# Expert phase: semaphores that start with a credit, shifted wait counts, and a shorter wait chain in the token gather

A Trainium2 kernel in raw Bass, reviewed for correctness before it was run.

## The reference

~~~python
import math
import jax, jax.numpy as jnp
from jax import lax
import numpy as np
D_MODEL = 1024
BATCH = 1
SEQ = 128
DEPTH = 2
DEC_BATCH = 1
DEC_SEQ = 512
PAST_LEN = 128
GRID_W = 64
N_HEADS = 8
N_KV = 2
HEAD_DIM = 64
GQA = N_HEADS // N_KV
WINDOW = 128
BLOCK = 128
ATT_SCALE = HEAD_DIM ** -0.5
ROPE_BASE = 10000.0
ROPE_PAIRS = HEAD_DIM // 4
DN_HEADS = 4
DK = 128
DV = 128
DN_CONV = 5
CHUNK = 64
N_DIR = 2
ATT_Q = N_HEADS * HEAD_DIM
ATT_KV = N_KV * HEAD_DIM
DN_QK = DN_HEADS * DK
DN_V = DN_HEADS * DV
DN_CONV_CH = 2 * DN_QK + DN_V
MIX_WIDTH = ATT_Q + DN_V
IN_DIM = ATT_Q + 2 * ATT_KV + DN_CONV_CH + DN_V + 2 * N_DIR * DN_HEADS
SPLIT_POINTS = (ATT_Q, ATT_Q + ATT_KV, ATT_Q + 2 * ATT_KV, ATT_Q + 2 * ATT_KV + DN_CONV_CH,
                ATT_Q + 2 * ATT_KV + DN_CONV_CH + DN_V,
                ATT_Q + 2 * ATT_KV + DN_CONV_CH + DN_V + N_DIR * DN_HEADS)
N_EXPERTS = 16
N_GROUPS = 4
EXPERTS_PER_GROUP = N_EXPERTS // N_GROUPS
TOP_K = 2
D_FF = 512
EPS = 1e-6
kernel_name = "hybrid_swa_gdn_grouped_moe_diffusion_step"
def rms_norm(x, gain):
    xf = x.astype(jnp.float32)
    y = xf * lax.rsqrt(jnp.mean(xf * xf, axis=-1, keepdims=True) + EPS) * gain.astype(jnp.float32)
    return y.astype(x.dtype)
def l2_normalize(x):
    xf = x.astype(jnp.float32)
    return xf * lax.rsqrt(jnp.sum(xf * xf, axis=-1, keepdims=True) + EPS)
def modulation(cond, w_ada_l, b_ada_l):
    m = jnp.einsum('nd,de->ne', cond, w_ada_l.astype(jnp.float32)) + b_ada_l.astype(jnp.float32)
    return jnp.split(m[:, None, :], 6, axis=-1)
def adaln(x, gain, shift, scale):
    return (rms_norm(x, gain).astype(jnp.float32) * (1.0 + scale) + shift).astype(x.dtype)
def residual(x, gate, out):
    return x + (gate * out.astype(jnp.float32)).astype(x.dtype)
def axial_rope_tables(n_tokens):
    rows = n_tokens // GRID_W
    pos = jnp.arange(rows * GRID_W)
    row = (pos // GRID_W).astype(jnp.float32)
    col = (pos % GRID_W).astype(jnp.float32)
    inv = ROPE_BASE ** (-jnp.arange(ROPE_PAIRS, dtype=jnp.float32) / ROPE_PAIRS)
    ang = jnp.stack([row[:, None] * inv, col[:, None] * inv], axis=1)
    return jnp.cos(ang), jnp.sin(ang)
def apply_rope(x, cos, sin):
    B, L, H, _ = x.shape
    xr = x.astype(jnp.float32).reshape(B, L, H, 2, 2, ROPE_PAIRS)
    x0, x1 = xr[..., 0, :], xr[..., 1, :]
    c = cos[None, :, None]
    s = sin[None, :, None]
    out = jnp.stack([x0 * c - x1 * s, x0 * s + x1 * c], axis=-2)
    return out.reshape(B, L, H, HEAD_DIM).astype(x.dtype)
def centred_conv(x, w):
    L = x.shape[1]
    pad = (DN_CONV - 1) // 2
    xp = jnp.pad(x, ((0, 0), (pad, pad), (0, 0)))
    out = xp[:, 0:L] * w[0]
    for i in range(1, DN_CONV):
        out = out + xp[:, i:i + L] * w[i]
    return out
def mixer_inputs(h, w_in, conv_w, a_log, dt_bias, q_gain, k_gain):
    B, L, _ = h.shape
    p = jnp.einsum('bld,de->ble', h, w_in)
    qa, ka, va, qkvd, z, a, bt = jnp.split(p, SPLIT_POINTS, axis=-1)
    qa = rms_norm(qa.reshape(B, L, N_HEADS, HEAD_DIM), q_gain)
    ka = rms_norm(ka.reshape(B, L, N_KV, HEAD_DIM), k_gain)
    va = va.reshape(B, L, N_KV, HEAD_DIM)
    qkvd = jax.nn.silu(centred_conv(qkvd, conv_w))
    qd, kd, vd = jnp.split(qkvd, (DN_QK, 2 * DN_QK), axis=-1)
    qd = l2_normalize(qd.reshape(B, L, DN_HEADS, DK)) * (DK ** -0.5)
    kd = l2_normalize(kd.reshape(B, L, DN_HEADS, DK))
    vd = vd.reshape(B, L, DN_HEADS, DV).astype(jnp.float32)
    a = a.reshape(B, L, N_DIR, DN_HEADS).astype(jnp.float32)
    bt = bt.reshape(B, L, N_DIR, DN_HEADS).astype(jnp.float32)
    g = -jnp.exp(a_log.astype(jnp.float32)) * jax.nn.softplus(a + dt_bias.astype(jnp.float32))
    beta = jax.nn.sigmoid(bt)
    return qa, ka, va, qd, kd, vd, g, beta, z
def gated_delta_chunked(q, k, v, g, beta, s0):
    B, L, H, _ = q.shape
    n = L // CHUNK
    def blocks(t):
        t = t.astype(jnp.float32).reshape((B, n, CHUNK, H) + t.shape[3:])
        return jnp.moveaxis(t, 3, 1)
    q, k, v, g, beta = blocks(q), blocks(k), blocks(v), blocks(g), blocks(beta)
    gc = jnp.cumsum(g, axis=-1)
    causal = jnp.tril(jnp.ones((CHUNK, CHUNK), dtype=bool))
    strict = jnp.tril(jnp.ones((CHUNK, CHUNK), dtype=bool), -1)
    decay = jnp.exp(jnp.where(causal, gc[..., :, None] - gc[..., None, :], -jnp.inf))
    kb = k * beta[..., None]
    a_mat = jnp.where(strict, jnp.einsum('bhnik,bhnjk->bhnij', kb, k) * decay, 0.0)
    rhs = jnp.concatenate([v * beta[..., None], kb * jnp.exp(gc)[..., None]], axis=-1)
    sol = lax.linalg.triangular_solve(a_mat + jnp.eye(CHUNK, dtype=jnp.float32), rhs,
                                      left_side=True, lower=True, unit_diagonal=True)
    u0, w = sol[..., :DV], sol[..., DV:]
    qk = jnp.where(causal, jnp.einsum('bhnik,bhnjk->bhnij', q, k) * decay, 0.0)
    q_dec = q * jnp.exp(gc)[..., None]
    k_dec = k * jnp.exp(gc[..., -1:] - gc)[..., None]
    g_tot = jnp.exp(gc[..., -1])
    def step(S, xs):
        u0_c, w_c, qk_c, qd_c, kd_c, gt_c = xs
        u = u0_c - jnp.einsum('bhck,bhkv->bhcv', w_c, S)
        o = jnp.einsum('bhck,bhkv->bhcv', qd_c, S) + jnp.einsum('bhij,bhjv->bhiv', qk_c, u)
        S = S * gt_c[..., None, None] + jnp.einsum('bhck,bhcv->bhkv', kd_c, u)
        return S, o
    xs = (jnp.moveaxis(u0, 2, 0), jnp.moveaxis(w, 2, 0), jnp.moveaxis(qk, 2, 0),
          jnp.moveaxis(q_dec, 2, 0), jnp.moveaxis(k_dec, 2, 0), jnp.moveaxis(g_tot, 2, 0))
    s_final, o = lax.scan(step, s0.astype(jnp.float32), xs)
    o = jnp.moveaxis(jnp.moveaxis(o, 0, 2), 1, 3).reshape(B, L, H, DV)
    return o, s_final
def gdn_bidirectional(q, k, v, g, beta, s0):
    o_f, s_f = gated_delta_chunked(q, k, v, g[:, :, 0], beta[:, :, 0], s0[:, 0])
    flip = lambda t: jnp.flip(t, axis=1)
    o_b, s_b = gated_delta_chunked(flip(q), flip(k), flip(v), flip(g[:, :, 1]), flip(beta[:, :, 1]), s0[:, 1])
    return o_f + flip(o_b), jnp.stack([s_f, s_b], axis=1)
def gated_head_norm(o, z, gain):
    B, L = o.shape[:2]
    y = rms_norm(o, gain) * jax.nn.silu(z.reshape(B, L, DN_HEADS, DV).astype(jnp.float32))
    return y.reshape(B, L, DN_V).astype(z.dtype)
def sink_logits(sink, shape):
    return jnp.broadcast_to(sink.astype(jnp.float32).reshape(N_KV, GQA)[:, :, None, None],
                            shape[:-1] + (1,))
def context_attention(q, k, v, sink):
    B, L = q.shape[:2]
    qg = q.reshape(B, L, N_KV, GQA, HEAD_DIM)
    s = jnp.einsum('bqkgd,bskd->bkgqs', qg, k).astype(jnp.float32) * ATT_SCALE
    p = jax.nn.softmax(jnp.concatenate([s, sink_logits(sink, s.shape)], axis=-1), axis=-1)[..., :L]
    o = jnp.einsum('bkgqs,bskd->bqkgd', p.astype(v.dtype), v)
    return o.reshape(B, L, ATT_Q)
def banded_attention(q, k, v, k_ctx, v_ctx, sink):
    B, L = q.shape[:2]
    nb = L // BLOCK
    n_ctx = k_ctx.shape[1]
    qb = q.reshape(B, nb, BLOCK, N_KV, GQA, HEAD_DIM)
    def windows(t):
        tp = jnp.pad(t, ((0, 0), (BLOCK, BLOCK), (0, 0), (0, 0))).reshape(B, nb + 2, BLOCK, N_KV, HEAD_DIM)
        return jnp.concatenate([tp[:, :-2], tp[:, 1:-1], tp[:, 2:]], axis=2)
    kw, vw = windows(k), windows(v)
    s_loc = jnp.einsum('bnqkgd,bnskd->bnkgqs', qb, kw).astype(jnp.float32) * ATT_SCALE
    qi = jnp.arange(BLOCK)[:, None]
    kj = jnp.arange(3 * BLOCK)[None, :]
    key_pos = jnp.arange(nb)[:, None, None] * BLOCK - BLOCK + kj
    valid = (jnp.abs(kj - BLOCK - qi) <= WINDOW) & (key_pos >= 0) & (key_pos < L)
    s_loc = jnp.where(valid[None, :, None, None], s_loc, -jnp.inf)
    s_ctx = jnp.einsum('bnqkgd,bskd->bnkgqs', qb, k_ctx).astype(jnp.float32) * ATT_SCALE
    s = jnp.concatenate([s_loc, s_ctx, sink_logits(sink, s_loc.shape)], axis=-1)
    p = jax.nn.softmax(s, axis=-1).astype(v.dtype)
    n_loc = 3 * BLOCK
    o = (jnp.einsum('bnkgqs,bnskd->bnqkgd', p[..., :n_loc], vw)
         + jnp.einsum('bnkgqs,bskd->bnqkgd', p[..., n_loc:n_loc + n_ctx], v_ctx))
    return o.reshape(B, L, ATT_Q)
def context_mixer(h, w_in, conv_w, a_log, dt_bias, q_gain, k_gain, sink, o_gain, w_out):
    qa, ka, va, qd, kd, vd, g, beta, z = mixer_inputs(h, w_in, conv_w, a_log, dt_bias, q_gain, k_gain)
    att = context_attention(qa, ka, va, sink)
    s0 = jnp.zeros((h.shape[0], N_DIR, DN_HEADS, DK, DV), jnp.float32)
    o_dn, s_ctx = gdn_bidirectional(qd, kd, vd, g, beta, s0)
    dn = gated_head_norm(o_dn, z, o_gain)
    out = jnp.einsum('blm,md->bld', jnp.concatenate([att, dn.astype(att.dtype)], axis=-1), w_out)
    return out, ka, va, s_ctx
def latent_mixer(h, k_ctx, v_ctx, s0, cos, sin, w_in, conv_w, a_log, dt_bias, q_gain, k_gain, sink, o_gain, w_out):
    qa, ka, va, qd, kd, vd, g, beta, z = mixer_inputs(h, w_in, conv_w, a_log, dt_bias, q_gain, k_gain)
    qa = apply_rope(qa, cos, sin)
    ka = apply_rope(ka, cos, sin)
    att = banded_attention(qa, ka, va, k_ctx.astype(qa.dtype), v_ctx.astype(va.dtype), sink)
    o_dn, _ = gdn_bidirectional(qd, kd, vd, g, beta, s0)
    dn = gated_head_norm(o_dn, z, o_gain)
    return jnp.einsum('blm,md->bld', jnp.concatenate([att, dn.astype(att.dtype)], axis=-1), w_out)
def routed_moe(h, router_w, router_bias, w_gate, w_up, w_down):
    B, L, D = h.shape
    t = h.reshape(B * L, D)
    scores = jax.nn.sigmoid(jnp.einsum('td,de->te', t, router_w).astype(jnp.float32))
    biased = (scores + router_bias.astype(jnp.float32)).reshape(-1, N_GROUPS, EXPERTS_PER_GROUP)
    group_score = lax.top_k(biased, TOP_K)[0].sum(-1)
    _, g_idx = lax.top_k(group_score, 1)
    in_group = jnp.take_along_axis(biased, g_idx[:, :, None], axis=1)[:, 0]
    _, e_local = lax.top_k(in_group, TOP_K)
    e_idx = g_idx * EXPERTS_PER_GROUP + e_local
    gate = jnp.take_along_axis(scores, e_idx, axis=1)
    gate = gate / jnp.sum(gate, axis=-1, keepdims=True)
    flat_e = e_idx.reshape(-1)
    order = jnp.argsort(flat_e)
    tok = order // TOP_K
    sizes = jnp.bincount(flat_e, length=N_EXPERTS).astype(jnp.int32)
    xs = t[tok].astype(w_gate.dtype)
    hid = jax.nn.silu(lax.ragged_dot(xs, w_gate, sizes)) * lax.ragged_dot(xs, w_up, sizes)
    y = lax.ragged_dot(hid, w_down, sizes)
    y = y * gate.reshape(-1)[order][:, None].astype(y.dtype)
    return jnp.zeros((B * L, D), y.dtype).at[tok].add(y).reshape(B, L, D)
def setup_inputs(seed: int = 0) -> dict:
    key = jax.random.key(seed)
    ks = jax.random.split(key, 26)
    f32 = jnp.float32
    def nrm(k, shape, s):
        return jax.random.normal(k, shape, f32) * s
    def gain(k, shape):
        return 1.0 + 0.02 * jax.random.normal(k, shape, f32)
    dt = jnp.exp(jax.random.uniform(ks[14], (DEPTH, N_DIR, DN_HEADS), f32, math.log(1e-3), math.log(1e-1)))
    return {
        "x_prompt": nrm(ks[0], (BATCH, SEQ, D_MODEL), 1.0),
        "x_sample": nrm(ks[1], (DEC_BATCH, DEC_SEQ, D_MODEL), 1.0),
        "cache_k": nrm(ks[2], (DEC_BATCH, DEPTH, PAST_LEN, N_KV, HEAD_DIM), 1.0),
        "cache_v": nrm(ks[3], (DEC_BATCH, DEPTH, PAST_LEN, N_KV, HEAD_DIM), 1.0),
        "state_dn": nrm(ks[4], (DEC_BATCH, DEPTH, N_DIR, DN_HEADS, DK, DV), DK ** -0.5),
        "c": nrm(ks[5], (DEC_BATCH, D_MODEL), 1.0),
        "c_ctx": nrm(ks[6], (D_MODEL,), 1.0),
        "w_ada": nrm(ks[7], (DEPTH, D_MODEL, 6 * D_MODEL), 0.5 * D_MODEL ** -0.5),
        "b_ada": nrm(ks[8], (DEPTH, 6 * D_MODEL), 0.02),
        "norm_attn": gain(ks[9], (DEPTH, D_MODEL)),
        "norm_ffn": gain(ks[10], (DEPTH, D_MODEL)),
        "w_in": nrm(ks[11], (DEPTH, D_MODEL, IN_DIM), D_MODEL ** -0.5),
        "conv_w": nrm(ks[12], (DEPTH, DN_CONV, DN_CONV_CH), DN_CONV ** -0.5),
        "a_log": jnp.log(jax.random.uniform(ks[13], (DEPTH, N_DIR, DN_HEADS), f32, 1.0, 16.0)),
        "dt_bias": dt + jnp.log(-jnp.expm1(-dt)),
        "q_norm": gain(ks[15], (DEPTH, HEAD_DIM)),
        "k_norm": gain(ks[16], (DEPTH, HEAD_DIM)),
        "sink": nrm(ks[17], (DEPTH, N_HEADS), 0.5),
        "o_norm": gain(ks[18], (DEPTH, DV)),
        "w_out": nrm(ks[19], (DEPTH, MIX_WIDTH, D_MODEL), MIX_WIDTH ** -0.5),
        "router_w": nrm(ks[20], (D_MODEL, N_EXPERTS), D_MODEL ** -0.5),
        "router_bias": nrm(ks[21], (N_EXPERTS,), 0.01),
        "w_gate": nrm(ks[22], (DEPTH, N_EXPERTS, D_MODEL, D_FF), D_MODEL ** -0.5),
        "w_up": nrm(ks[23], (DEPTH, N_EXPERTS, D_MODEL, D_FF), D_MODEL ** -0.5),
        "w_down": nrm(ks[24], (DEPTH, N_EXPERTS, D_FF, D_MODEL), D_FF ** -0.5),
    }
def reference(x_prompt, x_sample, cache_k, cache_v, state_dn, c, c_ctx, w_ada, b_ada, norm_attn, norm_ffn,
              w_in, conv_w, a_log, dt_bias, q_norm, k_norm, sink, o_norm, w_out, router_w, router_bias,
              w_gate, w_up, w_down):
    cond_ctx = jax.nn.silu(c_ctx.astype(jnp.float32))[None, :]
    cond_lat = jax.nn.silu(c.astype(jnp.float32))
    cos, sin = axial_rope_tables(x_sample.shape[1])
    xp, xs = x_prompt, x_sample
    k_list, v_list, s_list = [], [], []
    for l in range(DEPTH):
        mix_w = (w_in[l], conv_w[l], a_log[l], dt_bias[l], q_norm[l], k_norm[l], sink[l], o_norm[l], w_out[l])
        moe_w = (router_w, router_bias, w_gate[l], w_up[l], w_down[l])
        sh1, sc1, gt1, sh2, sc2, gt2 = modulation(cond_ctx, w_ada[l], b_ada[l])
        mix, k_c, v_c, s_c = context_mixer(adaln(xp, norm_attn[l], sh1, sc1), *mix_w)
        xp = residual(xp, gt1, mix)
        xp = residual(xp, gt2, routed_moe(adaln(xp, norm_ffn[l], sh2, sc2), *moe_w))
        k_list.append(k_c)
        v_list.append(v_c)
        s_list.append(s_c)
        sh1, sc1, gt1, sh2, sc2, gt2 = modulation(cond_lat, w_ada[l], b_ada[l])
        mix = latent_mixer(adaln(xs, norm_attn[l], sh1, sc1), cache_k[:, l], cache_v[:, l], state_dn[:, l],
                           cos, sin, *mix_w)
        xs = residual(xs, gt1, mix)
        xs = residual(xs, gt2, routed_moe(adaln(xs, norm_ffn[l], sh2, sc2), *moe_w))
    new_k = jnp.stack(k_list, axis=1)
    new_v = jnp.stack(v_list, axis=1)
    new_state = jnp.stack(s_list, axis=1)
    return (xp, xs, new_k, new_v, new_state)
_drawn_inputs = setup_inputs
def setup_inputs(seed=0):
    import zlib
    import numpy as np
    out = dict(_drawn_inputs(seed))
    spreads = {}
    factors = {'q_norm': 8.0,
     'k_norm': 2.762,
     'sink': 8.0,
     'o_norm': 3.459,
     'cache_k': 8.0,
     'cache_v': 8.0}
    for name, (base, spread) in spreads.items():
        noise = np.random.default_rng([zlib.crc32(name.encode()), seed]).standard_normal(out[name].shape)
        drawn = base * np.exp(spread * noise) if base else spread * noise
        out[name] = __import__('jax').numpy.asarray(drawn.astype(out[name].dtype))
    for name, factor in factors.items():
        out[name] = (out[name] * factor).astype(out[name].dtype)
    return out
~~~

## The kernel before

This version passed the check below.

Parts that the change does not touch are left out, as marked.

~~~python
from contextlib import ExitStack
import concourse.bass as bass
from concourse import mybir
import numpy as np
ALU = mybir.AluOpType
ACT = mybir.ActivationFunctionType
AX = mybir.AxisListType
F32 = mybir.dt.float32
I32 = mybir.dt.int32
P = 128
D = 1024
KD = D // P
DEPTH = 2
SEQ, DEC_SEQ, PAST = 128, 512, 128
NT = (SEQ + DEC_SEQ) // P
T = NT * P
GRID_W = 64
NH, NKV, HD = 8, 2, 64
GQA = NH // NKV
NDIR, DH, DK = 2, 4, 128
NCONV = 5
CONV_CH = 3 * DH * DK
CT = CONV_CH // P
ATT_Q, ATT_KV = NH * HD, NKV * HD
DNV = DH * DK
# ... lines 26 to 28 left out
IN_DIM = AB0 + 2 * NDIR * DH
NE, NG, EPG = 16, 4, 4
FF = 512
KF = FF // P
EPS = 1e-6
ATT_SCALE = HD ** -0.5
ROPE_BASE, PAIRS = 10000.0, HD // 4
LEVELS = [2, 4, 8, 16, 32, 64]
MAXC = 2 * T // P + NE - 1
BIG = 1e30
LINE = 2 + SEQ + 4 + DEC_SEQ + 2
OUTL = LINE - 4
LAT = SEQ + 4
# ... lines 42 to 69 left out
class Phase:
    def __init__(self, nc, ctx, name):
        self.nc, self.ctx, self.name, self.sems, self.soft = nc, ctx, name, [], []
    def sb(self, name, shape, dt=F32):
        return self.ctx.enter_context(self.nc.sbuf_tensor(f"{self.name}_{name}", shape, dt))
    def sem(self, name):
        s = self.ctx.enter_context(self.nc.semaphore(f"{self.name}_{name}"))
# ... lines 77 to 147 left out
def modulation_phase(nc, l, A, G):
    NGRP = 6 * D // 512
    with ExitStack() as ctx:
        ph = Phase(nc, ctx, "modulation")
        RS = 3
# ... lines 153 to 198 left out
class Adaln:
# ... lines 200 to 217 left out
    def act_stats(self, act):
        G = self.G
# ... lines 220 to 261 left out
def projection_phase(nc, l, A, G):
    with ExitStack() as ctx:
# ... lines 264 to 266 left out
        RS = 2
# ... lines 268 to 278 left out
        RB = [4, 5, 6, 7]
# ... lines 280 to 375 left out
def delta_prep_phase(nc, l, A, G, M):
    with ExitStack() as ctx:
# ... lines 378 to 383 left out
        NQK = 2 * DH
# ... lines 385 to 495 left out
def attention_phase(nc, l, A, G, M):
    QK = NH + NKV
    with ExitStack() as ctx:
# ... lines 499 to 522 left out
        NGR = len(groups)
# ... lines 524 to 531 left out
        with nc.Block() as block:
# ... lines 533 to 546 left out
            def _(dve):
# ... lines 548 to 582 left out
                def stat(i):
                    t, hp, run, cx = groups[i]
                    b, nk = i % 2, (len(run) + len(cx)) * P
                    S = G.ps[:, 2 * b:2 * b + 2, :]
# ... lines 587 to 707 left out
def delta_phase(nc, l, A, G, M):
    LV = len(LEVELS)
    with ExitStack() as ctx:
        ph = Phase(nc, ctx, "delta")
        E = ph.sb("decay", [P, 2, DH, P])
        Bt = ph.sb("Bt", [P, 2, DH, P])
        QK = ph.sb("QK", [P, 2, DH, P])
        X = ph.sb("X", [P, 2, DH, P])
        Y = ph.sb("Y", [P, 2, DH, P])
# ... lines 717 to 721 left out
        S = ph.sb("S", [P, 2, NDIR, DH, P])
        names = ("chain s_in s_zero s_out r_p g_p kq_p xt_p t1_p xx_p yy_p ks_p xz_p qs_p qku_p ds_p "
                 "dm_done b_done qk_done y_done x_done e_done x0_done t1_done nt_done z_done u_done u2_done o_done st_done").split()
        s_ = {n: ph.sem(n) for n in names}
# ... lines 726 to 733 left out
        with nc.Block() as block:
# ... lines 735 to 753 left out
            def _(pe):
                for s in range(NT):
# ... lines 756 to 775 left out
                    for d in range(2):
                        pe.wait_ge(s_["y_done"], lev(s, 0, d, LV + 1))
                        for h in range(DH):
                            mm = pe.transpose(G.ps[:, d, h * P:(h + 1) * P], Y[:, d, h, :], G.c("ident"))
                        mm.then_inc(s_["xt_p"], 1)
                    for v in range(LV):
                        for d in range(2):
# ... lines 783 to 832 left out
            def _(act):
                for s in range(NT):
# ... lines 835 to 837 left out
                    for d in range(2):
                        act.wait_ge(s_["xt_p"], at(s, d))
                        act.activation(flat(X[:, d]), G.ps[:, d, :], ACT.Copy).then_inc(s_["x0_done"], 1)
                    for v in range(LV):
# ... lines 842 to 990 left out
                        pe.wait_ge(dve_took, t - 1)
                    for half in range(2):
                        for k in range(4):
                            at = (4 * half + k) * P
                            tr = pe.transpose(G.ps[:, 2 * (t % 2) + half, k * P:(k + 1) * P], M.mix[:, t, at:at + P], G.c("ident"))
                        tr.then_inc(turned, 1)
                pe.wait_ge(w_in_, 32)
                for t in range(NT):
                    pe.wait_ge(act_took, t + 1)
                    pe.wait_ge(dve_took, t + 1)
                    for h in range(2):
                        r = 2 * t + h
                        if r >= 4:
                            pe.wait_ge(mul_done, r - 3)
                        for k in range(KD):
                            mm = pe.matmul(G.ps[:, 4 + r % 4, :], mT[:, k, t * P:(t + 1) * P], wo[:, h, k, :],
                                           start=(k == 0), stop=(k == KD - 1))
                        mm.then_inc(out_p, 1)
        ph.close()
def router_phase(nc, l, A, G, R):
    with ExitStack() as ctx:
        ph = Phase(nc, ctx, "router")
        hT = ph.sb("h2T", [P, KD, T])
        rows = ph.sb("h2rows", [P, NT, D])
        ada = Adaln(ph, G, A, 1, hT, rows)
        rw = ph.sb("rw", [P, KD, NE])
        rb = ph.sb("rb", [P, NE])
        sc, bi, sel, slot, tmp, tmp2 = (ph.sb(n, [P, NT, NE]) for n in ("sc", "bi", "sel", "slot", "rt_tmp", "rt_tmp2"))
        rank = ph.sb("rank", [P, NT * NG, EPG])
        cmp = ph.sb("cmp", [P, NT * NG, EPG])
        gs, gsel, grank, gcmp = (ph.sb(n, [P, NT, NG]) for n in ("gs", "gsel", "grank", "gcmp"))
        sAB = ph.sb("sAB", [P, 2, NT])
        den = ph.sb("den", [P, NT])
        cnt = ph.sb("cnt", [P, 4, NE + 1])
        tokens = ph.sb("tokens_i", [P, NT], I32)
        par_in, chain, logit_p, sig_done, sel_ready, pos_p, ids, rows_out, idx_in, idx_f, idx_p, tables = (
            ph.sem(n) for n in "par_in chain logit_p sig_done sel_ready pos_p ids rows_out idx_in idx_f idx_p tables".split())
        scat = ph.dma_sem(G.soft["scattered"])
        idx_row = ph.sb("idx_row", [MAXC, P], I32)
        idx_rf = ph.sb("idx_rf", [MAXC, P])
        with nc.Block() as block:
            @block.sync
            def _(sp):
                sp.dma_start(rw[:, :, :], A.router_w.rearrange("(k p) e -> p k e", p=P)).then_inc(par_in, 16)
                sp.dma_start(rb[:, :], A.router_bias.unsqueeze(0).to_broadcast([P, NE])).then_inc(par_in, 16)
                ada.load(sp)
                for t in range(NT):
                    sp.wait_ge(ada.h_ready, t + 1)
                    sp.dma_start(A.h_table[t * P:(t + 1) * P, :], rows[:, t, :]).then_inc(rows_out, 16)
                sp.wait_ge(scat, 16 * 2 * NT)
                sp.dma_start(idx_row[:, :], A.idx_table.rearrange("(r p) o -> r (p o)", p=P)).then_inc(idx_in, 16)
                sp.wait_ge(rows_out, 16 * NT)
            @block.gpsimd
            def _(pool):
                pool.wait_ge(ids, 3)
                for n in range(2):
                    for t in range(NT):
                        pool.indirect_dma_start(out=A.idx_table, out_offset=bass.IndirectOffsetOnAxis(ap=R.slots[:, n, t:t + 1], axis=0),
                                                in_=tokens[:, t:t + 1], in_offset=None).then_inc(scat, 16)
                pool.wait_ge(scat, 16 * 2 * NT)
            @block.scalar
            def _(act):
                ada.act_stats(act)
                for t in range(NT):
                    ada.act_take(act, t)
                act.wait_ge(logit_p, 1)
                act.activation(sc[:, :, :].rearrange("p t e -> p (t e)"), G.ps[:, 4, 0:NT * NE], ACT.Sigmoid).then_inc(sig_done, 1)
            @block.tensor
            def _(pe):
                for t in range(NT):
                    ada.pe_tile(pe, t)
                pe.wait_ge(ada.act_took, NT)
                pe.wait_ge(ada.dve_took, NT)
                pe.wait_ge(par_in, 32)
                for t in range(NT):
                    for k in range(KD):
                        mm = pe.matmul(G.ps[:, 4, t * NE:(t + 1) * NE], hT[:, k, t * P:(t + 1) * P], rw[:, k, :],
                                       start=(k == 0), stop=(k == KD - 1))
                mm.then_inc(logit_p, 1)
                pe.wait_ge(sel_ready, 1)
                for t in range(NT):
                    for n in range(t + 1):
                        pe.matmul(G.ps[:, 5, t * NE:(t + 1) * NE], G.c("before" if n == t else "ones"), sel[:, n, :],
                                  start=(n == 0), stop=(n == t))
                for n in range(NT):
                    mm = pe.matmul(G.ps[:, 6, 0:NE], G.c("ones"), sel[:, n, :], start=(n == 0), stop=(n == NT - 1))
                mm.then_inc(pos_p, 1)
                pe.wait_ge(idx_f, 1)
                pe.transpose(G.ps[:, 7, 0:MAXC], idx_rf[:, :], G.c("ident")[0:MAXC, 0:MAXC]).then_inc(idx_p, 1)
            @block.vector
            def _(dve):
                ch = Chain(dve, chain)
                for t in range(NT):
                    ada.dve_tile(dve, t)
                dve.wait_ge(par_in, 32)
                dve.wait_ge(sig_done, 1)
                def ranks(out, c, v, n):
                    ch.link(dve.memset(out, 0.0))
                    m = v.shape[1]
                    for j in range(n):
                        if j:
                            dve.tensor_tensor(c[:, :, 0:j], v[:, :, j:j + 1].to_broadcast([P, m, j]), v[:, :, 0:j], ALU.is_gt)
                        if j < n - 1:
                            dve.tensor_tensor(c[:, :, j + 1:n], v[:, :, j:j + 1].to_broadcast([P, m, n - 1 - j]), v[:, :, j + 1:n],
                                              ALU.is_ge)
                        ch.link(dve.memset(c[:, :, j:j + 1], 0.0))
                        ch.link(dve.tensor_tensor(out, out, c, ALU.add))
                by4 = lambda a: a[:, :, :].rearrange("p t (g e) -> p (t g) e", e=EPG)
                ch.link(dve.tensor_tensor(bi[:, :, :], sc[:, :, :], row(rb[:, :], NT), ALU.add))
                ranks(rank[:, :, :], cmp[:, :, :], by4(bi), EPG)
                ch.link(dve.tensor_scalar(rank[:, :, :], rank[:, :, :], 2.0, None, ALU.is_lt))
                ch.link(dve.tensor_tensor(cmp[:, :, :], by4(bi), rank[:, :, :], ALU.mult))
                ch.link(dve.tensor_reduce(gs[:, :, :].rearrange("p t g -> p (t g)"), cmp[:, :, :], AX.X, ALU.add))
                ranks(grank[:, :, :], gcmp[:, :, :], gs[:, :, :], NG)
                ch.link(dve.tensor_scalar(gsel[:, :, :], grank[:, :, :], 1.0, None, ALU.is_lt))
                dve.tensor_tensor(by4(sel), rank[:, :, :], col(gsel[:, :, :].rearrange("p t g -> p (t g)"), EPG),
                                  ALU.mult).then_inc(sel_ready, 1)
                dve.wait_ge(sel_ready, 1)
                dve.wait_ge(pos_p, 1)
                ch.link(dve.memset(cnt[:, :, :], 0.0))
                ch.link(dve.tensor_copy(cnt[:, 0, 1:], G.ps[:, 6, 0:NE]))
                ch.link(dve.tensor_scalar(cnt[:, 1, 1:], cnt[:, 1, 1:], 1.0, None, ALU.add))
                for c in range(1, NT):
                    ch.link(dve.tensor_scalar(cnt[:, 2, 1:], cnt[:, 0, 1:], float(c * P), None, ALU.is_gt))
                    ch.link(dve.tensor_tensor(cnt[:, 1, 1:], cnt[:, 1, 1:], cnt[:, 2, 1:], ALU.add))
                dve.tensor_copy(R.chunks[:, 0:NE], cnt[:, 1, 1:]).then_inc(tables, 1)
                a, b = 1, 2
                for s in (1, 2, 4, 8, 16):
                    ch.link(dve.tensor_copy(cnt[:, b, 0:s], cnt[:, a, 0:s]))
                    ch.link(dve.tensor_tensor(cnt[:, b, s:], cnt[:, a, s:], cnt[:, a, 0:NE + 1 - s], ALU.add))
                    a, b = b, (3 if b == 2 else 2)
                dve.tensor_copy(R.base[:, :], cnt[:, a, :]).then_inc(tables, 1)
                ch.link(dve.tensor_scalar(cnt[:, 0, :], cnt[:, a, :], float(P), None, ALU.mult))
                ps3 = G.ps[:, 5, 0:NT * NE].rearrange("p (t e) -> p t e", e=NE)
                ch.link(dve.tensor_tensor(slot[:, :, :], ps3, row(cnt[:, 0, 0:NE], NT), ALU.add))
                ch.link(dve.tensor_scalar(tmp[:, :, :], sel[:, :, :], -1e6, 1e6, ALU.mult, ALU.add))
                ch.link(dve.tensor_tensor(tmp[:, :, :], tmp[:, :, :], slot[:, :, :], ALU.add))
                ch.link(dve.tensor_reduce(sAB[:, 0, :], tmp[:, :, :], AX.X, ALU.min))
                ch.link(dve.tensor_tensor(tmp2[:, :, :], sel[:, :, :], slot[:, :, :], ALU.mult))
                ch.link(dve.tensor_reduce(sAB[:, 1, :], tmp2[:, :, :], AX.X, ALU.max))
                for n in range(2):
                    dve.tensor_copy(R.slots[:, n, :], sAB[:, n, :]).then_inc(ids, 1)
                dve.tensor_copy(tokens[:, :], G.c("tokens")).then_inc(ids, 1)
                for n in range(2):
                    ch.link(dve.tensor_tensor(tmp[:, :, :], slot[:, :, :], col(sAB[:, n, :], NE), ALU.is_equal))
                    ch.link(dve.tensor_tensor(tmp[:, :, :], tmp[:, :, :], sc[:, :, :], ALU.mult))
                    ch.link(dve.tensor_reduce(R.gates[:, n, :], tmp[:, :, :], AX.X, ALU.add))
                ch.link(dve.tensor_tensor(den[:, :], R.gates[:, 0, :], R.gates[:, 1, :], ALU.add))
                ch.link(dve.reciprocal(den[:, :], den[:, :]))
                for n in range(2):
                    ch.link(dve.tensor_tensor(R.gates[:, n, :], R.gates[:, n, :], den[:, :], ALU.mult))
                dve.wait_ge(idx_in, 16)
                dve.tensor_copy(idx_rf[:, :], idx_row[:, :]).then_inc(idx_f, 1)
                dve.wait_ge(idx_p, 1)
                dve.tensor_copy(R.idx[:, :], G.ps[:, 7, 0:MAXC]).then_inc(tables, 1)
        ph.close()
def expert_phase(nc, l, A, G, R):
    with ExitStack() as ctx:
        ph = Phase(nc, ctx, "expert")
        wgu = ph.sb("wgu", [P, 2, 2, KD * FF])
        wd = ph.sb("wd", [P, 2, KF * D])
        xg = ph.sb("xg", [P, D])
        xT = ph.sb("xT", [P, KD, P])
        sg = ph.sb("sg", [P, FF])
        hid = ph.sb("hid", [P, FF])
        hidT = ph.sb("hidT", [P, KF, P])
        y = ph.sb("y", [P, D])
        cur = ph.sb("cur_idx", [P, 1], I32)
        wgu_in = [ph.sem(f"wgu_in{b}") for b in range(2)]
        wd_in = [ph.sem(f"wd_in{b}") for b in range(2)]
        picked, g_p, u_p, xt_p, ht_p, y_p, sg_done, hid_done, xa, xd, ht_done, ya, yd, y_out = (
            ph.sem(n) for n in ("picked g_p u_p xt_p ht_p y_p sg_done hid_done xa xd ht_done ya yd y_out").split())
        gathered = ph.dma_sem(G.soft["gathered"])
        passed = ph.sem("passed")
        def for_experts(eng, start, chunk, after=None):
            with eng.Fori(0, NE // 2) as pair:
                for b in range(2):
                    e = pair * 2 + b
                    n = eng.value_load(R.chunks[0:1, bass.ds(e, 1)], min_val=1, max_val=NT)
                    base = eng.value_load(R.base[0:1, bass.ds(e, 1)], min_val=0, max_val=MAXC - 1)
                    if start:
                        start(e, pair, b)
                    chunk(e, 0, base, b)
                    with eng.If(n > 1):
                        with eng.Fori(1, NT) as c:
                            with eng.If(n > c):
                                chunk(e, c, nc.s_assert_within(base + c, 1, MAXC - 1), b)
                    if after:
                        after(e, pair, b)
        with nc.Block() as block:
            @block.sync
            def _(sp):
                def src(w, e, half):
                    return w[bass.ds(l, 1), bass.ds(e, 1)].rearrange("a b (p k) n -> p (a b k n)", p=P)
                def load(e, b, end=None):
                    if end is not None:
                        sp.wait_ge(u_p, end)
                    sp.dma_start(wgu[:, b, 0, :], src(A.w_gate, e, 0)).then_inc(wgu_in[b], 16)
                    sp.dma_start(wgu[:, b, 1, :], src(A.w_up, e, 0)).then_inc(wgu_in[b], 16)
                    if end is not None:
                        sp.wait_ge(y_p, end * 2)
                    sp.dma_start(wd[:, b, :], src(A.w_down, e, 0)).then_inc(wd_in[b], 16)
                for b in range(2):
                    load(b, b)
                with sp.Fori(0, NE // 2 - 1) as pair:
                    for b in range(2):
                        end = sp.value_load(R.base[0:1, bass.ds(pair * 2 + b + 1, 1)], min_val=1, max_val=MAXC)
                        load(pair * 2 + (2 + b), b, end)
            @block.gpsimd
            def _(pool):
                def gather(e, c, k, b, column=None):
                    pool.wait_ge(gathered, k * 16)
                    pool.sem_inc(passed, 1)
                    pool.tensor_copy(cur[:, :], R.idx[:, bass.ds(k if column is None else column, 1)]).then_inc(picked, 1)
                    pool.wait_ge(picked, k + 1)
                    pool.wait_ge(xt_p, k)
                    pool.sem_inc(passed, 1)
                    pool.indirect_dma_start(out=xg[:, :], out_offset=None, in_=A.h_table,
                                            in_offset=bass.IndirectOffsetOnAxis(ap=cur[:, 0:1], axis=0)).then_inc(gathered, 16)
                for_experts(pool, None, gather)
                total = pool.value_load(R.base[0:1, NE:NE + 1], min_val=1, max_val=MAXC)
                gather(0, 0, total, 0, column=0)
                pool.wait_ge(gathered, total * 16 + 16)
                pool.sem_inc(passed, 1)
            @block.tensor
            def _(pe):
                def turn(k):
                    pe.wait_ge(gathered, k * 16 + 16)
                    for n in range(KD):
                        tr = pe.transpose(G.ps[:, 2 + n // 4, (n % 4) * P:(n % 4 + 1) * P], xg[:, n:D:KD], G.c("ident"))
                    tr.then_inc(xt_p, 1)
                pe.wait_ge(gathered, 16)
                turn(0)
                def weights(e, pair, b):
                    pe.wait_ge(wgu_in[b], pair * 32 + 32)
                def chunk(e, c, k, b):
                    pe.wait_ge(xa, k + 1)
                    pe.wait_ge(xd, k + 1)
                    pe.wait_ge(hid_done, k)
                    for n, done in ((0, g_p), (1, u_p)):
                        for q in range(KD):
                            mm = pe.matmul(G.ps[:, n, :], xT[:, q, :], wgu[:, b, n, q * FF:(q + 1) * FF],
                                           start=(q == 0), stop=(q == KD - 1))
                        mm.then_inc(done, 1)
                    turn(k + 1)
                    pe.wait_ge(hid_done, k + 1)
                    for q in range(KF):
                        tr = pe.transpose(G.ps[:, 4, q * P:(q + 1) * P], hid[:, q:FF:KF], G.c("ident"))
                    tr.then_inc(ht_p, 1)
                    if isinstance(c, int):
                        pe.wait_ge(wd_in[b], (e - b) * 8 + 16)
                    pe.wait_ge(ht_done, k + 1)
                    pe.wait_ge(ya, k)
                    pe.wait_ge(yd, k)
                    for h in range(2):
                        for q in range(KF):
                            mm = pe.matmul(G.ps[:, 5 + h, :], hidT[:, q, :], wd[:, b, q * D + h * 512:q * D + (h + 1) * 512],
                                           start=(q == 0), stop=(q == KF - 1))
                        mm.then_inc(y_p, 1)
                for_experts(pe, weights, chunk)
            @block.scalar
            def _(act):
                def take(k):
                    act.wait_ge(xt_p, k + 1)
                    act.wait_ge(u_p, k)
                    act.activation(xT[:, 0:4, :].rearrange("p k n -> p (k n)"), G.ps[:, 2, :], ACT.Copy).then_inc(xa, 1)
                act.wait_ge(xt_p, 1)
                act.activation(xT[:, 0:4, :].rearrange("p k n -> p (k n)"), G.ps[:, 2, :], ACT.Copy).then_inc(xa, 1)
                def chunk(e, c, k, b):
                    act.wait_ge(g_p, k + 1)
                    act.wait_ge(hid_done, k)
                    act.activation(sg[:, :], G.ps[:, 0, :], ACT.Silu).then_inc(sg_done, 1)
                    take(k + 1)
                    act.wait_ge(ht_p, k + 1)
                    act.wait_ge(y_p, k * 2)
                    act.activation(hidT[:, :, :].rearrange("p k n -> p (k n)"), G.ps[:, 4, :], ACT.Copy).then_inc(ht_done, 1)
                    act.wait_ge(y_p, k * 2 + 1)
                    act.wait_ge(y_out, k * 16)
                    act.activation(y[:, 0:512], G.ps[:, 5, :], ACT.Copy).then_inc(ya, 1)
                    act.wait_ge(ya, k + 1)
                    act.wait_ge(yd, k + 1)
                    dst = A.y_table.rearrange("(c p) n -> c p n", p=P)[bass.ds(k, 1)].rearrange("a p n -> p (a n)")
                    act.dma_start(dst, y[:, :]).then_inc(y_out, 16)
                for_experts(act, None, chunk)
                total = act.value_load(R.base[0:1, NE:NE + 1], min_val=1, max_val=MAXC)
                act.wait_ge(y_out, total * 16)
                act.sem_inc(passed, 1)
            @block.vector
            def _(dve):
                dve.wait_ge(xt_p, 1)
                dve.tensor_copy(xT[:, 4:8, :].rearrange("p k n -> p (k n)"), G.ps[:, 3, :]).then_inc(xd, 1)
                def chunk(e, c, k, b):
                    dve.wait_ge(sg_done, k + 1)
                    dve.wait_ge(u_p, k + 1)
                    dve.wait_ge(ht_p, k)
                    dve.tensor_tensor(hid[:, :], sg[:, :], G.ps[:, 1, :], ALU.mult).then_inc(hid_done, 1)
                    dve.wait_ge(xt_p, k + 2)
                    dve.tensor_copy(xT[:, 4:8, :].rearrange("p k n -> p (k n)"), G.ps[:, 3, :]).then_inc(xd, 1)
                    dve.wait_ge(y_p, k * 2 + 2)
                    dve.wait_ge(y_out, k * 16)
                    dve.tensor_copy(y[:, 512:1024], G.ps[:, 6, :]).then_inc(yd, 1)
                for_experts(dve, None, chunk)
        ph.close()
def combine_phase(nc, l, A, G, R):
    with ExitStack() as ctx:
        ph = Phase(nc, ctx, "combine")
        NBUF = 3
        yy = ph.sb("yy", [P, NBUF, 2, D])
        gate = ph.sb("gate2", [P, 2, D])
        got = [ph.dma_sem(G.soft[f"y_got{i}"]) for i in range(NBUF)]
        gate_in, first, both, gated, added = (ph.sem(n) for n in ("gate_in", "first", "both", "gated", "added"))
        with nc.Block() as block:
            @block.sync
            def _(sp):
                sp.dma_start(gate[:, :, :], A.mod_rows[:, 5 * D:6 * D].partition_broadcast(P)).then_inc(gate_in, 16)
            @block.gpsimd
            def _(pool):
                for t in range(NT):
                    if t >= NBUF:
                        pool.wait_ge(added, t - NBUF + 1)
                    for n in range(2):
                        pool.indirect_dma_start(out=yy[:, t % NBUF, n, :], out_offset=None, in_=A.y_table,
                                                in_offset=bass.IndirectOffsetOnAxis(ap=R.slots[:, n, t:t + 1], axis=0))\
                            .then_inc(got[t % NBUF], 16)
                for i in range(NBUF):
                    pool.wait_ge(got[i], 32 * len(range(i, NT, NBUF)))
            @block.scalar
            def _(act):
                for t in range(NT):
                    act.wait_ge(got[t % NBUF], 32 * (t // NBUF + 1))
                    act.activation(yy[:, t % NBUF, 0, :], yy[:, t % NBUF, 0, :], ACT.Copy, scale=R.gates[:, 0, t:t + 1]).then_inc(first, 1)
            @block.vector
            def _(dve):
                dve.wait_ge(gate_in, 16)
                for t in range(NT):
                    a, b = yy[:, t % NBUF, 0, :], yy[:, t % NBUF, 1, :]
                    dve.wait_ge(first, t + 1)
                    dve.scalar_tensor_tensor(out=b, in0=b, scalar=R.gates[:, 1, t:t + 1], in1=a,
                                             op0=ALU.mult, op1=ALU.add).then_inc(both, 1)
                    dve.wait_ge(both, t + 1)
                    dve.tensor_tensor(b, b, gate[:, int(t > 0), :], ALU.mult).then_inc(gated, 1)
                    dve.wait_ge(gated, t + 1)
                    dve.tensor_tensor(G.x[:, t, :], G.x[:, t, :], b, ALU.add).then_inc(added, 1)
        ph.close()
def store_phase(nc, A, G):
    with ExitStack() as ctx:
        out = ctx.enter_context(nc.semaphore("x_out"))
        with nc.Block() as block:
            @block.sync
            def _(sp):
                sp.dma_start(A.y_prompt[0], G.x[:, 0, :]).then_inc(out, 16)
                sp.dma_start(A.y_sample[0].rearrange("(t p) n -> p t n", p=P), G.x[:, 1:NT, :]).then_inc(out, 16)
                sp.wait_ge(out, 32)
class Names:
    pass
def build(nc, A, const_cols, n_const, layers=DEPTH):
    with ExitStack() as top:
        def sb(name, shape, dt=F32, ctx=top):
            return ctx.enter_context(nc.sbuf_tensor(name, shape, dt))
        G = Names()
        G.ps = top.enter_context(nc.psum_tensor("ps", [P, 8, 512], F32))
        G.const = sb("consts_sb", [P, n_const])
        G.c = lambda name: G.const[:, const_cols[name][0]:const_cols[name][1]]
        G.x = sb("x_sb", [P, NT, D])
        G.eps, G.lnq = sb("eps", [P, 1]), sb("lnq", [P, 1])
        G.condT = sb("condT", [P, 2 * KD])
        G.soft = {n: top.enter_context(nc.semaphore(n)) for n in
                  ("table_out", "scattered", "gathered", "y_got0", "y_got1", "y_got2")}
        A.mod_rows = nc.dram_tensor("mod_rows", [2, 6 * D], F32, kind="Internal").ap()
        A.idx_table = nc.dram_tensor("idx_table", [MAXC * P, 1], I32, kind="Internal").ap()
        A.h_table = nc.dram_tensor("h_table", [T, D], F32, kind="Internal").ap()
        A.y_table = nc.dram_tensor("y_table", [MAXC * P, D], F32, kind="Internal").ap()
        setup_phase(nc, A, G)
        with nc.Fori(0, layers) as l:
            modulation_phase(nc, l, A, G)
            with ExitStack() as mixer:
                G.qkvT = sb("qkvT", [P, CT, OUTL], ctx=mixer)
                G.qkv = sb("qkv", [P, NT, ATT_Q + 2 * ATT_KV], ctx=mixer)
                G.z = sb("z", [P, NT, DNV], ctx=mixer)
                G.ab = sb("ab", [P, NT, 2 * NDIR * DH], ctx=mixer)
                projection_phase(nc, l, A, G)
                M = Names()
                M.g, M.beta, M.gc, M.gtot, M.dec, M.egc = (
                    sb("dn_" + n, [P, NDIR, NT, DH], ctx=mixer) for n in ("g", "beta", "gc", "gtot", "dec", "egc"))
                M.krow = sb("krow", [P, NT, DH * DK], ctx=mixer)
                M.vrow = sb("vrow", [P, NT, DH * DK], ctx=mixer)
                M.mix = sb("mix", [P, NT, D], ctx=mixer)
                delta_prep_phase(nc, l, A, G, M)
                attention_phase(nc, l, A, G, M)
                with ExitStack() as o_ctx:
                    M.o = sb("o", [P, NT, DNV], ctx=o_ctx)
                    delta_phase(nc, l, A, G, M)
                    output_phase(nc, l, A, G, M)
            with ExitStack() as moe:
                R = Names()
                R.slots = sb("slots", [P, 2, NT], I32, ctx=moe)
                R.gates = sb("gates", [P, 2, NT], ctx=moe)
                R.chunks = sb("chunks", [P, NE], I32, ctx=moe)
                R.base = sb("chunk_base", [P, NE + 1], I32, ctx=moe)
                R.idx = sb("slot_tokens", [P, MAXC], I32, ctx=moe)
                router_phase(nc, l, A, G, R)
                expert_phase(nc, l, A, G, R)
                combine_phase(nc, l, A, G, R)
        store_phase(nc, A, G)
_INS = ['x_prompt', 'x_sample', 'cache_k', 'cache_v', 'state_dn', 'c', 'c_ctx', 'w_ada', 'b_ada', 'norm_attn', 'norm_ffn',
        'w_in', 'conv_w', 'a_log', 'dt_bias', 'q_norm', 'k_norm', 'sink', 'o_norm', 'w_out', 'router_w', 'router_bias',
        'w_gate', 'w_up', 'w_down']
_OUTS = [("y_prompt", (1, SEQ, D)), ("y_sample", (1, DEC_SEQ, D)), ("new_k", (1, DEPTH, SEQ, NKV, HD)),
         ("new_v", (1, DEPTH, SEQ, NKV, HD)), ("new_state", (1, DEPTH, NDIR, DH, DK, DK))]
def kernel(**inputs):
    import concourse.bacc as bacc
    from concourse.bass_utils import run_bass_kernel_spmd
    nc = bacc.Bacc("TRN2", target_bir_lowering=False, num_devices=1)
    cols, consts = constants()
    arrays, A = {}, Names()
    for name in _INS:
        a = np.ascontiguousarray(inputs[name])
        arrays["in_" + name] = a
        A.__dict__[name] = nc.dram_tensor("in_" + name, a.shape, mybir.dt.from_np(a.dtype), kind="ExternalInput").ap()
    arrays["in_consts"] = consts
    A.consts = nc.dram_tensor("in_consts", consts.shape, F32, kind="ExternalInput").ap()
    for name, shape in _OUTS:
        A.__dict__[name] = nc.dram_tensor("out_" + name, shape, F32, kind="ExternalOutput").ap()
    build(nc, A, cols, consts.shape[1])
    r = run_bass_kernel_spmd(nc, [arrays], core_ids=[0])
    return tuple(r.results[0]["out_" + name] for name, _ in _OUTS)
~~~

## The change

The expert phase paces five engines over a dynamic number of chunks, and many of its waits concern the previous chunk, so they asked for zero on the first one. The change gives seven semaphores (`xt_p`, `ht_p`, `y_p`, `ya`, `yd`, `hid_done`, `y_out`) one credit at the start of the phase and raises every wait on them to match, so that each wait has a real increment behind it. It also drops waits that others imply: the gather now waits once on `xt_p` instead of on `gathered` and then `xt_p`, and TensorE no longer waits twice before its first turn.

~~~diff
--- before.py
+++ after.py
@@ -1187,9 +1187,9 @@
                         sp.wait_ge(u_p, end)
                     sp.dma_start(wgu[:, b, 0, :], src(A.w_gate, e, 0)).then_inc(wgu_in[b], 16)
                     sp.dma_start(wgu[:, b, 1, :], src(A.w_up, e, 0)).then_inc(wgu_in[b], 16)
                     if end is not None:
-                        sp.wait_ge(y_p, end * 2)
+                        sp.wait_ge(y_p, end * 2 + 1)
                     sp.dma_start(wd[:, b, :], src(A.w_down, e, 0)).then_inc(wd_in[b], 16)
                 for b in range(2):
                     load(b, b)
                 with sp.Fori(0, NE // 2 - 1) as pair:
@@ -1198,13 +1198,12 @@
                         load(pair * 2 + (2 + b), b, end)
             @block.gpsimd
             def _(pool):
                 def gather(e, c, k, b, column=None):
-                    pool.wait_ge(gathered, k * 16)
+                    pool.wait_ge(xt_p, k + 1)
                     pool.sem_inc(passed, 1)
                     pool.tensor_copy(cur[:, :], R.idx[:, bass.ds(k if column is None else column, 1)]).then_inc(picked, 1)
                     pool.wait_ge(picked, k + 1)
-                    pool.wait_ge(xt_p, k)
                     pool.sem_inc(passed, 1)
                     pool.indirect_dma_start(out=xg[:, :], out_offset=None, in_=A.h_table,
                                             in_offset=bass.IndirectOffsetOnAxis(ap=cur[:, 0:1], axis=0)).then_inc(gathered, 16)
                 for_experts(pool, None, gather)
@@ -1218,31 +1217,32 @@
                     pe.wait_ge(gathered, k * 16 + 16)
                     for n in range(KD):
                         tr = pe.transpose(G.ps[:, 2 + n // 4, (n % 4) * P:(n % 4 + 1) * P], xg[:, n:D:KD], G.c("ident"))
                     tr.then_inc(xt_p, 1)
-                pe.wait_ge(gathered, 16)
+                for s in (xt_p, ht_p, y_p):
+                    pe.sem_inc(s, 1)
                 turn(0)
                 def weights(e, pair, b):
                     pe.wait_ge(wgu_in[b], pair * 32 + 32)
                 def chunk(e, c, k, b):
                     pe.wait_ge(xa, k + 1)
                     pe.wait_ge(xd, k + 1)
-                    pe.wait_ge(hid_done, k)
+                    pe.wait_ge(hid_done, k + 1)
                     for n, done in ((0, g_p), (1, u_p)):
                         for q in range(KD):
                             mm = pe.matmul(G.ps[:, n, :], xT[:, q, :], wgu[:, b, n, q * FF:(q + 1) * FF],
                                            start=(q == 0), stop=(q == KD - 1))
                         mm.then_inc(done, 1)
                     turn(k + 1)
-                    pe.wait_ge(hid_done, k + 1)
+                    pe.wait_ge(hid_done, k + 2)
                     for q in range(KF):
                         tr = pe.transpose(G.ps[:, 4, q * P:(q + 1) * P], hid[:, q:FF:KF], G.c("ident"))
                     tr.then_inc(ht_p, 1)
                     if isinstance(c, int):
                         pe.wait_ge(wd_in[b], (e - b) * 8 + 16)
                     pe.wait_ge(ht_done, k + 1)
-                    pe.wait_ge(ya, k)
-                    pe.wait_ge(yd, k)
+                    pe.wait_ge(ya, k + 1)
+                    pe.wait_ge(yd, k + 1)
                     for h in range(2):
                         for q in range(KF):
                             mm = pe.matmul(G.ps[:, 5 + h, :], hidT[:, q, :], wd[:, b, q * D + h * 512:q * D + (h + 1) * 512],
                                            start=(q == 0), stop=(q == KF - 1))
@@ -1250,45 +1250,49 @@
                 for_experts(pe, weights, chunk)
             @block.scalar
             def _(act):
                 def take(k):
-                    act.wait_ge(xt_p, k + 1)
+                    act.wait_ge(xt_p, k + 2)
                     act.wait_ge(u_p, k)
                     act.activation(xT[:, 0:4, :].rearrange("p k n -> p (k n)"), G.ps[:, 2, :], ACT.Copy).then_inc(xa, 1)
-                act.wait_ge(xt_p, 1)
+                act.sem_inc(ya, 1)
+                act.sem_inc(y_out, 16)
+                act.wait_ge(xt_p, 2)
                 act.activation(xT[:, 0:4, :].rearrange("p k n -> p (k n)"), G.ps[:, 2, :], ACT.Copy).then_inc(xa, 1)
                 def chunk(e, c, k, b):
                     act.wait_ge(g_p, k + 1)
-                    act.wait_ge(hid_done, k)
+                    act.wait_ge(hid_done, k + 1)
                     act.activation(sg[:, :], G.ps[:, 0, :], ACT.Silu).then_inc(sg_done, 1)
                     take(k + 1)
-                    act.wait_ge(ht_p, k + 1)
-                    act.wait_ge(y_p, k * 2)
+                    act.wait_ge(ht_p, k + 2)
+                    act.wait_ge(y_p, k * 2 + 1)
                     act.activation(hidT[:, :, :].rearrange("p k n -> p (k n)"), G.ps[:, 4, :], ACT.Copy).then_inc(ht_done, 1)
-                    act.wait_ge(y_p, k * 2 + 1)
-                    act.wait_ge(y_out, k * 16)
+                    act.wait_ge(y_p, k * 2 + 2)
+                    act.wait_ge(y_out, k * 16 + 16)
                     act.activation(y[:, 0:512], G.ps[:, 5, :], ACT.Copy).then_inc(ya, 1)
-                    act.wait_ge(ya, k + 1)
-                    act.wait_ge(yd, k + 1)
+                    act.wait_ge(ya, k + 2)
+                    act.wait_ge(yd, k + 2)
                     dst = A.y_table.rearrange("(c p) n -> c p n", p=P)[bass.ds(k, 1)].rearrange("a p n -> p (a n)")
                     act.dma_start(dst, y[:, :]).then_inc(y_out, 16)
                 for_experts(act, None, chunk)
                 total = act.value_load(R.base[0:1, NE:NE + 1], min_val=1, max_val=MAXC)
-                act.wait_ge(y_out, total * 16)
+                act.wait_ge(y_out, total * 16 + 16)
                 act.sem_inc(passed, 1)
             @block.vector
             def _(dve):
-                dve.wait_ge(xt_p, 1)
+                for s in (hid_done, yd):
+                    dve.sem_inc(s, 1)
+                dve.wait_ge(xt_p, 2)
                 dve.tensor_copy(xT[:, 4:8, :].rearrange("p k n -> p (k n)"), G.ps[:, 3, :]).then_inc(xd, 1)
                 def chunk(e, c, k, b):
                     dve.wait_ge(sg_done, k + 1)
                     dve.wait_ge(u_p, k + 1)
-                    dve.wait_ge(ht_p, k)
+                    dve.wait_ge(ht_p, k + 1)
                     dve.tensor_tensor(hid[:, :], sg[:, :], G.ps[:, 1, :], ALU.mult).then_inc(hid_done, 1)
-                    dve.wait_ge(xt_p, k + 2)
+                    dve.wait_ge(xt_p, k + 3)
                     dve.tensor_copy(xT[:, 4:8, :].rearrange("p k n -> p (k n)"), G.ps[:, 3, :]).then_inc(xd, 1)
-                    dve.wait_ge(y_p, k * 2 + 2)
-                    dve.wait_ge(y_out, k * 16)
+                    dve.wait_ge(y_p, k * 2 + 3)
+                    dve.wait_ge(y_out, k * 16 + 16)
                     dve.tensor_copy(y[:, 512:1024], G.ps[:, 6, :]).then_inc(yd, 1)
                 for_experts(dve, None, chunk)
         ph.close()
 def combine_phase(nc, l, A, G, R):
~~~

## The check

The check is the build for the chip, then a run in the instruction-level simulator with its race detector on. The run must end, and the outputs must be finite and agree with the reference within bounds. The ways it can end:

A. it passes
B. a data race: two accesses to the same memory (SBUF, PSUM or DRAM) that nothing orders, a PSUM bank conflict among them
C. a semaphore race: a wait that different increments can meet, or an increment or clear that is not ordered with a wait and can change what the wait sees
D. deadlock or hang: instructions wait on each other for ever, whether the build finds the cycle, the simulator stops, or the run times out
E. NaN or inf turns up in an output or on the way
F. wrong values: finite, but they differ from the reference by more than the check allows
G. a read of memory that was never written or still holds another tile's data, or an access out of bounds
H. the build refuses the kernel: no space, an operand or instruction that the hardware rules do not allow, or a check of the builder such as low-precision accumulation
I. the chip stops the program with an error

## The review, before the run

The change adds an offset to seven semaphores, so the first question is whether every wait moved by that offset. Let N be the total number of chunks, with N ≤ MAXC = 25.

**Counts**
- `xt_p` receives 1 plus turns 0..N, giving N+2. The last `take(N)` waits for N+2, DVE's `k + 3` at k = N-1 is N+2, and Pool's final gather waits for N+1.
- `ht_p` ends at N+1. ACT's last `k + 2` is N+1, and DVE's `k + 1` is N.
- `y_p` ends at 2N+1. DVE's `k * 2 + 3` reaches 2N+1, ACT's waits became 2k+1 and 2k+2, and SP's became `end * 2 + 1`. All moved by one.
- `hid_done`, `ya` and `yd` end at N+1. The largest waits, `k + 2`, reach N+1.
- `y_out` ends at 16N+16, which is the value of ACT's closing wait.
- `g_p`, `u_p`, `xa`, `xd`, `sg_done`, `ht_done`, `picked` and `gathered` have no credit, and their remaining waits are unchanged.

**Start-up**
PE posts its credits before `turn(0)`, which waits for `gathered` ≥ 16. Pool's gather 0 needs `xt_p` ≥ 1, which the credit supplies, so there is no cycle. ACT and DVE post theirs before their first wait. In steady state, PE's `turn(k + 1)` needs gather k+1. That gather needs `xt_p` ≥ k+2, meaning turn k, which is already complete.

**Credit against the next increment**
Each credit is consumed before the next increment of the same semaphore can occur:
- `xt_p`: Pool waits for 1, and the gather then lets PE run `turn(0)`.
- `hid_done`: ACT and PE wait for 1 before `sg_done` and `u_p`, both of which DVE needs before its multiply.
- `ht_p`: DVE waits for 1 before the multiply that PE's hid transposes need.
- `y_p`: ACT waits for 1 before `ht_done`, which PE needs for the y matmuls.
- `ya`, `yd`: PE waits for 1 before those matmuls, and the y copies wait for their `y_p`.
- `y_out`: ACT waits for 16 before the y copy, and so before the first store is issued.

No wait can be met by an unordered mix of credit and real increment.

**Buffers on the gather path**
- `cur`: the copy for chunk k must follow DMA k-1's reading of the indices. Pool no longer waits on `gathered`, but `pool.wait_ge(xt_p, k + 1)` means turn k-1 finished. That turn began with `pe.wait_ge(gathered, k * 16 + 16)` at index k-1, so DMA k-1 had completed.
- `xg`: DMA k overwrites it after the same `xt_p` wait, so the transposes of turn k-1 have read it. The wait moved earlier in Pool's order and still precedes the DMA.
- `picked` still orders the copy into `cur` before the DMA. Pool's closing wait on `gathered` is kept.

**Other buffers and banks**
- Banks 0 and 1 are protected by PE's `hid_done` ≥ k+1, banks 2 and 3 by `xa` and `xd`, bank 4 by `ht_done`, and banks 5 and 6 by `ya` and `yd`.
- `hidT` reuse, `hid` reuse and both halves of `y` keep their former conditions after the offset is removed.
- SP's `wd` reload still waits for the last y matmul of the expert being replaced.
- Shapes, indices and arithmetic are untouched.

**Least trusted place**
`act.sem_inc(y_out, 16)` raises a semaphore that DMAs also increment. The Trainium skill's "DMA: Bandwidth & Descriptors" advises a dedicated DMA semaphore that is zero at first use. Here the value is a whole 16, stores are serialised by ACT's own `y_out` wait, and every wait is a multiple of 16, so no partial completion can satisfy one early. A tool rule against mixing the two kinds of increment would be the likeliest objection.

The immediate credits also need the previous phase's semaphore clear to be ordered before this block. That code is not shown, but SP's weight loads and Pool's `picked` already increment near block entry in the passing version.

Chances: A 77%, B 4%, C 8%, D 3%, E 1%, F 1%, G 1%, H 4%, I 1%.

Forecast: A

## The result

The version passed the check.

## Which parts matter

Each of these was run through the same check:

- the change without its part at lines 1243 to 1257 (from `pe.wait_ge(ya, k)`) of the kernel before: failed with a data race ("PsumBankConflict: PSUM bank conflict (core 0): PE WRITE(ps) and the earlier Activation READ(ps) both use PSUM bank 2, partitions 0-31, and nothing orders them: the earlier instruction is Activation instruction #314 and engine PE is only synchronized with Activation instructions through #313. Two engines may not access one 2048-byte PSUM bank within the same 32-partition quadrant at the same time, reads included and whether or not their bytes overlap (here partitions 0-127 on Activation and 0-127 on PE): the bank is one single-ported RAM per partition and")
- the change without its part at lines 1261 to 1276 (from `act.wait_ge(hid_done, k)`) of the kernel before: failed with a data race ("PsumBankConflict: PSUM bank conflict (core 0): Activation READ(ps) and the earlier PE WRITE(ps) both use PSUM bank 4, partitions 0-31, and nothing orders them: the earlier instruction is PE instruction #2190 and engine Activation is only synchronized with PE instructions through #2186. Two engines may not access one 2048-byte PSUM bank within the same 32-partition quadrant at the same time, reads included and whether or not their bytes overlap (here partitions 0-127 on PE and 0-127 on Activation): the bank is one single-ported RAM per partition and the h")
- the change without its part at lines 1280 to 1290 (from `dve.wait_ge(xt_p, 1)`) of the kernel before: failed with a data race ("PsumBankConflict: PSUM bank conflict (core 0): PE WRITE(ps) and the earlier DVE READ(ps) both use PSUM bank 3, partitions 0-31, and nothing orders them: the earlier instruction is DVE instruction #852 and engine PE is only synchronized with DVE instructions through #851. Two engines may not access one 2048-byte PSUM bank within the same 32-partition quadrant at the same time, reads included and whether or not their bytes overlap (here partitions 0-127 on DVE and 0-127 on PE): the bank is one single-ported RAM per partition and the hardware does not arbit")

## Why

The version passes because every semaphore that received a credit also had all its waits raised by that credit. A credited count therefore again means "credit plus k real events", as each wait assumes.

**Banks 2 and 3, the gathered rows turned for `xT`.** `pe.sem_inc(s, 1)` puts `xt_p` at 1 before `turn(0)` has written anything. `act.wait_ge(xt_p, 2)` and `dve.wait_ge(xt_p, 2)` hold the first copies until `turn(0)` ends. PE then waits for `xa` and `xd` before it goes on to the next turn.

Two runs show what an old count does here. With lines 1243 to 1257 left out, ACT's opening wait is `act.wait_ge(xt_p, 1)` again, which the credit alone meets. The run failed on bank 2: a PE write against an earlier Activation read that PE is not synchronised with. With lines 1280 to 1290 left out, the same happened on bank 3 with DVE. By the code, the opening copies fit both messages: they could run before `turn(0)`, which waits for neither engine.

Those two parts also hold the credits for `ya`, `y_out`, `hid_done` and `yd`. Counting says their absence would also stall later waits. In both runs a bank conflict was reported first, so the stall was not run.

**Bank 4, the turned `hid`.** ACT's `act.wait_ge(ht_p, k + 2)` means the credit plus k+1 transposed blocks. With lines 1261 to 1276 left out it is `ht_p, k + 1` again, one block short. The run failed with an Activation read of bank 4 against an earlier PE write.

The message has ACT synchronised through PE #2186, and the write is #2190. That gap of four agrees with `KF` = 4 transposes after the turn that `take(k + 1)` waits for.

**`cur` and `xg` in the gather.** `pool.wait_ge(xt_p, k + 1)` means the credit plus turns 0 to k-1. Turn k-1 began with `pe.wait_ge(gathered, k * 16 + 16)` at index k-1, so DMA k-1 had landed and `cur` was free. That turn's end also means `xg` had been read. One wait does the work of the two it replaces.

A wait of `xt_p, k` would be met one turn early. For k = 1 the credit alone would let the DMA overwrite `xg` while `turn(0)` might still read it (not run).

**`wd` reload.** Each chunk adds 2 to `y_p`, so `end * 2 + 1` is the credit plus both halves of all `end` chunks. The old `end * 2` would be met with the last half still to come, while it might still read `wd` (not run).

**Credit against real increment.** Each first real increment depends on a wait that has already consumed the credit. For `xt_p`, Pool waits for 1, issues gather 0, and only then can `turn(0)` finish. For `y_out`, ACT waits for 16 before its half of `y`. DVE waits for 16 before its own half, and the store needs both halves through `ya` and `yd`.

**What the runs do not settle.** The changes in SP's `load`, in `gather`, and in PE's code before line 1243 were not left out separately. The need for the credits and raised counts there rests on counting. Whether the change alters the speed was not run.

## On a chip

The simulator pass does not show how a chip treats `y_out`, which ACT raises by 16 before the stores count on it; the Trainium skill's "DMA: Bandwidth & Descriptors" says a DMA semaphore should be dedicated and must be 0 at first DMA use. The code limits the exposure, because ACT's wait on `y_out` keeps one store in flight and every wait is a whole multiple of 16, but neither makes the semaphore 0 at first use, and no chip run is shown.

## The review in hindsight

The forecast was right. The deciding step was to total each credited semaphore and compare the total with its largest wait, then to check that "Each credit is consumed before the next increment of the same semaphore can occur". The runs with parts left out confirm that those three groups of edits are needed: each run failed with its group missing. They do not test each raised count alone.

There are two small gaps. The proof for `y_out` named only ACT's wait. DVE also waits on `y_out`, and that is safe because ACT's `act.wait_ge(yd, k + 2)` stands before each store.

The review also checked end totals more fully than the first trip of each old count. The left-out runs failed with PSUM bank conflicts, which by the code fit a wait met too early. The review put 8% on a semaphore race against 4% on a data race. All three left-out runs were data races, though those odds were for the full change, which passed.

## What to carry to other kernels

When a semaphore gets a starting credit, list every wait on it on every engine and raise each by exactly that credit; in the runs here, leaving a group of these edits out let an engine read or write a PSUM bank unordered. Test the opening waits first, since the credit alone can meet an old count before any work is done. When a wait is dropped as implied, name the later event that implies it and the line that makes it so. A credit on a DMA semaphore goes against the skill, which asks for one that is dedicated and 0 at first DMA use; a simulator pass does not clear it for a chip.
